# A change to a kernel

A Trainium2 kernel in Tile. Each change is traced through the code before it is run; then its result is given, and at the end why.

## The inputs

From the reference program:

~~~python
D_MODEL = 1024
BATCH = 1
SEQ = 2048
DEPTH = 2
N_A_LAYERS = DEPTH // 2
N_B_LAYERS = DEPTH - N_A_LAYERS
SSM_EXPAND = 2
D_INNER = SSM_EXPAND * D_MODEL
SSM_HEAD_DIM = 64
SSM_HEADS = D_INNER // SSM_HEAD_DIM
SSM_GROUPS = 4
SSM_STATE = 128
CONV_WIDTH = 4
CHUNK = 256
CONV_DIM = D_INNER + 2 * SSM_GROUPS * SSM_STATE
SSM_IN_DIM = D_INNER + CONV_DIM + SSM_HEADS
MLA_HEADS = 16
QK_NOPE = 64
QK_ROPE = 32
V_HEAD = 64
Q_LORA = 384
KV_LORA = 256
ROPE_BASE = 10000.0
Q_BLOCK = 128
MLA_IN_DIM = Q_LORA + MLA_HEADS * V_HEAD
EPS = 1e-6
kernel_name = "yoco_mamba2_mla_hybrid"
~~~

The reference program's inputs, by name, type and shape:

~~~text
x: float32 [1, 2048, 1024]
positions: int32 [1, 2048]
g_pre: float32 [2, 1024]
ssm_w_in: float32 [1, 1024, 5152]
ssm_conv_w: float32 [1, 4, 3072]
ssm_conv_b: float32 [1, 3072]
ssm_dt_bias: float32 [1, 32]
ssm_A_log: float32 [1, 32]
ssm_D: float32 [1, 32]
ssm_g_out: float32 [1, 2048]
ssm_w_out: float32 [1, 2048, 1024]
kv_g_in: float32 [1024]
kv_w_down: float32 [1024, 288]
kv_g_latent: float32 [256]
kv_w_up: float32 [256, 2048]
mla_w_in: float32 [1, 1024, 1408]
mla_g_q: float32 [1, 384]
mla_w_uq: float32 [1, 384, 1536]
mla_w_out: float32 [1, 1024, 1024]
g_final: float32 [1024]
~~~

## The kernel

This version passes the check below. Parts that the changes do not touch are left out, as marked.

~~~python
from contextlib import ExitStack
import numpy as np
import concourse.bass as bass
import concourse.tile as tile
from concourse import mybir
from concourse._compat import with_exitstack
F32 = mybir.dt.float32
F32R = mybir.dt.float32r
BF16 = mybir.dt.bfloat16
I32 = mybir.dt.int32
AF = mybir.ActivationFunctionType
ALU = mybir.AluOpType
AX = mybir.AxisListType
PSUM = bass.MemoryType.PSUM
DRAM = bass.MemoryType.DRAM
P = 128
T = 2048
D = 1024
# ... lines 19 to 21 left out
NH = 16
EPS = 1e-6
TB = 512
NB = T // TB
KD = D // P
NEG = -1.0e30
# ... lines 28 to 33 stand in the diff
CREDIT = (
    (("VT",), ("TV",), ("VT",), ("TV",)),
    (("", "VTVT"), ("", "TTVV"), ("", "TTVV"), ("", "TTVV")),
    (("TT", "", "VVTV"), ("TV", "", "VTTV"), ("TV", "", "TTVV"), ("TTV", "", "TVV")),
    (("T", "", "", "VVTTVTV"), ("T", "V", "", "VTTVTV"), ("T", "V", "V", "TVTTV"), ("TV", "V", "", "TVTVT")),
# ... lines 39 to 48 left out
PACKED = (("ident", P), ("triu", P), ("mask", P), ("g0", KD), ("go", 16), ("cw", 96), ("cb", 24),
          ("g1", KD), ("gk", KD), ("gkl", 2), ("gqs", 3), ("inv", 1),
          ("dtb", H), ("ea", H), ("Dsk", H))
PACK = sum(n for _, n in PACKED)
C1, C2, C3 = 6.28125, 1.93500518798828125e-3, 3.01991598196e-7
class Net:
# ... lines 55 to 58 left out
    def name(self, s):
        self.n += 1
        return f"{s}_{self.n}"
    def t(self, pool, tag, shape, dt=F32, bufs=None):
        return pool.tile(shape, dt, name=self.name(tag), tag=tag, bufs=bufs)
    def mm3(self, out, l_hi, l_lo, r_hi, r_lo, start, stop):
        mm = self.nc.tensor.matmul
        mm(out, l_hi, r_hi, start=start, stop=False)
        mm(out, l_hi, r_lo, start=False, stop=False)
        mm(out, l_lo, r_hi, start=False, stop=stop)
    def split(self, hi, lo, src, scale=None):
        nc = self.nc
        if scale is None:
            nc.scalar.activation(hi, src, AF.Copy)
            nc.vector.tensor_tensor(lo, src, hi.bitcast(F32), ALU.subtract)
# ... lines 74 to 85 stand in the diff
        x = self.t(pool, "rsx", [P, 4])[:, :n]
        v.tensor_scalar(x, ms, EPS, None, ALU.add)
        b = self.t(pool, "rsb", [P, 4], I32)[:, :n]
        v.tensor_scalar(b, x.bitcast(I32), 1, None, ALU.logical_shift_right)
        y = self.t(pool, "rsy", [P, 4], bufs=6)[:, :n]
        v.tensor_scalar(y.bitcast(I32), b, -1, 0x5F3759DF, ALU.mult, ALU.add)
        for _ in range(3):
            s = self.t(pool, "rss", [P, 4])[:, :n]
            v.tensor_tensor(s, y, y, ALU.mult)
            q = self.t(pool, "rsq", [P, 4])[:, :n]
            v.scalar_tensor_tensor(q, x, -0.5, s, ALU.mult, ALU.mult)
            y2 = self.t(pool, "rsy", [P, 4], bufs=6)[:, :n]
            v.scalar_tensor_tensor(y2, q, 1.5, y, ALU.add, ALU.mult)
            y = y2
        return y
    def rows_rms(self, tiles, junk, width):
        nc = self.nc
        ms = self.t(self.sm, "ms", [P, 4])
        for i, (x, j) in enumerate(zip(tiles, junk)):
# ... lines 105 to 112 stand in the diff
    def constants(self, cp):
        nc, a = self.nc, self.a
        self.pack = cp.tile([P, PACK], F32, name="pack")
        self.idb = cp.tile([P, P], BF16, name="idb")
        self.mk = cp.tile([P, 2 * P], BF16, name="mk")
# ... lines 118 to 121 left out
    def layer_constants(self, cp):
        nc, a = self.nc, self.a
        nc.sync.dma_start(self.pack, a["c_pack"])
        wdt = self.t(self.wp, "wraw", [P, TB], bufs=WRAW)
        nc.sync.dma_start(wdt[:, :KD * H].rearrange("p (k c) -> p k c", k=KD),
# ... lines 127 to 134 left out
        self.wdt = cp.tile([P, 2, KD * H], F32R, name="wdt")
        self.split(self.wdt[:, 0, :], self.wdt[:, 1, :], wdt[:, :KD * H])
        nc.vector.tensor_scalar(self.cw, self.cw, 0.5, None, ALU.mult)
        nc.vector.tensor_scalar(self.cb, self.cb, 0.5, None, ALU.mult)
        nc.vector.tensor_scalar(self.gqs, self.gqs, 96.0 ** -0.5, None, ALU.mult)
# ... lines 140 to 142 left out
    def layers(self):
        with ExitStack() as ctx:
            tc = self.tc
            early = ExitStack()
            self.hh = early.enter_context(tc.tile_pool(name="hh", bufs=8, side="right"))
            self.wp = ctx.enter_context(tc.tile_pool(name="wp", bufs=4))
            self.sp = ctx.enter_context(tc.tile_pool(name="sp", bufs=2))
            cp = ctx.enter_context(tc.tile_pool(name="fc", bufs=1))
            self.fd = ctx.enter_context(tc.tile_pool(name="fd", bufs=2, space=DRAM))
            self.mamba(cp)
            self.mla(early)
    def mamba(self, cp):
        nc = self.nc
        self.state = [None] * G
        self.xn, self.xT, self.dtv, self.conv, self.sz, self.yT, self.rr, self.hs = {}, {}, {}, {}, {}, {}, {}, {}
        items = [(b, g) for b in range(NB) for g in range(G)]
        self.load_x(0, self.a["x"][0:TB], 2)
        self.layer_constants(cp)
        for part in (self.prep(0, self.g0), self.steps(0), self.xbc(0, 0), self.zgate(0, 0)):
            for _ in part:
                pass
        for n, (b, g) in enumerate(items):
            parts, total = [], 0
            if n:
                parts.append(self.outp(*items[n - 1]))
                total += 8
            if n + 1 < len(items):
                parts += [self.xbc(*items[n + 1]), self.zgate(*items[n + 1])]
                total += 24
            else:
                parts += [self.mla_gate(0, 0), self.mla_gate(0, 1)]
                total += 16
            if g == G - 2 and b + 1 < NB:
                self.load_x(b + 1, self.a["x"][(b + 1) * TB:(b + 2) * TB])
                parts += [self.prep(b + 1, self.g0), self.steps(b + 1)]
                total += 3
            elif g == G - 2:
                self.load_x(NB, self.h_d[0:TB])
                parts.append(self.prep(NB))
                total += 2
            total = max(total, 24)
            scan, done, step = self.ssd(b, g), 0, 0
# ... lines 185 to 191 stand in the diff
                pass
        self.tail = self.outp(*items[-1])
    def load_x(self, b, src, n=1):
        nc = self.nc
        self.xn[b] = xs = [self.t(self.hh, "h", [P, D], bufs=8) for _ in range(4)]
        for i in range(4):
            nc.sync.dma_start(xs[i], src[i * P:(i + 1) * P, :])
        for m in range(n):
            part = xs[m * 4 // n:(m + 1) * 4 // n]
# ... lines 201 to 215 stand in the diff
        outs = []
        for chans, tag, bufs in (([16 + g, 20 + g], "BC", 4), ([4 * g + j for j in range(4)], "xs", 8)):
            banks = [self.t(self.pp, "mm", [P, TB], bufs=4) for _ in chans]
            for k in range(KD):
                rows = slice(k * P, (k + 1) * P)
                if tag == "BC":
                    both = w_in[rows, DI + DI:DI + DI + 1024].rearrange("p (n q c) -> p n q c", n=2, q=G)
                    with self.tc.high_priority(AHEAD):
                        raw = self.t(self.wp, "wraw", [P, TB], bufs=WRAW)
# ... lines 225 to 236 stand in the diff
                raw = self.t(self.sp, "craw", [P, TB + 3], bufs=2)
                nc.gpsimd.tensor_copy(raw[:, 0:3], self.halo[:, ch, :])
                nc.scalar.activation(raw[:, 3:], banks[i], AF.Copy)
                nc.gpsimd.tensor_copy(self.halo[:, ch, :], raw[:, TB:TB + 3])
                acc = self.t(self.sp, "cacc", [P, TB], bufs=2)
                wk = [self.cw[:, 4 * ch + k:4 * ch + k + 1] for k in range(4)]
                nc.scalar.activation(acc, raw[:, 0:TB], AF.Identity, scale=wk[0], bias=self.cb[:, ch:ch + 1])
                for k in range(1, 4):
                    nc.vector.scalar_tensor_tensor(acc, raw[:, k:k + TB], wk[k], acc, ALU.mult, ALU.add)
                o = self.t(self.sp, tag, [P, TB], bufs=bufs)
                nc.scalar.activation(o, acc, AF.Tanh)
                nc.vector.scalar_tensor_tensor(o, o, 1.0, acc, ALU.add, ALU.mult)
                outs.append(o)
        self.conv[b, g] = outs
    def zgate(self, b, g):
        nc, xT = self.nc, self.xT[b]
        banks = [self.t(self.pp, "mm", [P, TB], bufs=4) for _ in range(4)]
        for k in range(KD):
# ... lines 255 to 261 stand in the diff
        for i in range(4):
            sz = self.t(self.sp, "sz", [P, TB], bufs=5)
            nc.scalar.activation(sz, banks[i], AF.Tanh, scale=0.5)
            nc.vector.scalar_tensor_tensor(sz, sz, 1.0, banks[i], ALU.add, ALU.mult)
            out.append(sz)
        self.sz[b, g] = out
    def outp(self, b, g):
        nc, a, t0 = self.nc, self.a, b * TB
        if g == 0:
            self.hs[b] = [self.t(self.hh, "h", [P, D], bufs=8) for _ in range(4)]
            for i in range(4):
                nc.sync.dma_start(self.hs[b][i], a["x"][t0 + i * P:t0 + (i + 1) * P, :])
        hs, yT, rr = self.hs[b], self.yT.pop((b, g)), self.rr.pop((b, g))
        for n in range(2):
            banks = [self.t(self.pp, "mm", [P, TB], bufs=4) for _ in range(4)]
            for j in range(4):
                r0 = g * 512 + j * P
# ... lines 279 to 285 stand in the diff
            for i in range(4):
                hv = hs[i][:, n * 512:(n + 1) * 512]
                nc.vector.scalar_tensor_tensor(hv, banks[i], rr[:, i:i + 1], hv, ALU.mult, ALU.add)
            yield
        if g == G - 1:
            for i in range(4):
                nc.sync.dma_start(self.h_d[t0 + i * P:t0 + (i + 1) * P, :], hs[i])
                if "dbg_h" in a:
                    nc.sync.dma_start(a["dbg_h"][t0 + i * P:t0 + (i + 1) * P, :], hs[i])
    def steps(self, b):
        nc, v, xT = self.nc, self.nc.vector, self.xT[b]
        ps = self.t(self.pp, "tr", [P, TB], bufs=4)
        for k in range(KD):
            h = slice(k * H, (k + 1) * H)
            self.mm3(ps[0:H, :], self.wdt[:, 0, h], self.wdt[:, 1, h], xT[k][:, 0, :], xT[k][:, 1, :],
                     k == 0, k == KD - 1)
        wk = self.t(self.sp, "big", [P, D], bufs=2)
        rt = self.t(self.sp, "yt", [H, TB], bufs=2)
        nc.scalar.activation(rt, ps[0:H, :], AF.Copy)
        ps = self.t(self.pp, "tr", [P, TB], bufs=4)
        for c in range(4):
            nc.tensor.transpose(ps[:, c * H:(c + 1) * H], rt[:, c * P:(c + 1) * P], self.ident[0:H, 0:H])
        raw, e, q, p, dA, cT = (wk[:, n * P:n * P + P] for n in range(6))
# ... lines 309 to 314 left out
        v.tensor_tensor(v4(raw), v4(ps[:, :P]), b4(self.dtb), ALU.add)
        v.scalar_tensor_tensor(e, raw, -1.0, raw, ALU.mult, ALU.max)
        nc.scalar.activation(e, e, AF.Exp, scale=-1.0)
        v.tensor_scalar(q, e, 2.0, None, ALU.add)
        v.reciprocal(q, q)
        v.tensor_tensor(e, e, q, ALU.mult)
        v.tensor_tensor(q, e, e, ALU.mult)
        v.tensor_scalar(p, q, 2.0 / 17, 2.0 / 15, ALU.mult, ALU.add)
# ... lines 323 to 329 left out
        ps = self.t(self.pp, "tr", [P, TB], bufs=4)
# ... lines 331 to 335 left out
        nc.scalar.activation(ecum, cum, AF.Exp, scale=-1.0)
        nc.scalar.activation(dec, ps[:, P:2 * P], AF.Exp, scale=-1.0)
        v.tensor_tensor(wend, ps[:, P:2 * P], cum, ALU.subtract)
        nc.scalar.activation(wend, wend, AF.Exp, scale=-1.0)
# ... lines 340 to 345 left out
    def ssd(self, b, g):
        nc, v, act = self.nc, self.nc.vector, self.nc.scalar.activation
        dt, cum, ecum, dec, wend, cumT = self.dtv[b]
        BT, CT, *xs = self.conv.pop((b, g))
        szs = self.sz.pop((b, g))
        ms = self.t(self.sm, "ms", [P, 4])
        self.yT[b, g] = []
        def v8(x):
            return x.rearrange("p (h d) -> p h d", h=8)
        for c in range(4):
            s = slice(c * P, (c + 1) * P)
# ... lines 357 to 360 left out
            last = b == NB - 1 and c == 3
            E = self.t(self.sp, "big", [P, D], bufs=2).rearrange("p (h t) -> p h t", h=8)
            nc.sync.dma_start(E.rearrange("p h t -> p (h t)"),
                              cumT[h0:h0 + 8, :].rearrange("h t -> (h t)").partition_broadcast(P))
            pb = self.t(self.pp, "tr", [P, TB], bufs=4)
# ... lines 366 to 368 left out
            act(Bt, pb[:, 0:P], AF.Copy)
            CB = self.t(self.sp, "CB", [P, P], bufs=2)
            v.tensor_tensor(CB, pb[:, P:2 * P], self.triu, ALU.mult)
            for h in range(8):
                v.tensor_scalar(E[:, h, :], E[:, h, :], cum[:, h0 + h:h0 + h + 1], 0.0, ALU.subtract, ALU.max)
            act(E, E, AF.Exp, scale=-1.0)
            v.tensor_tensor(E, E, CB.unsqueeze(1).to_broadcast([P, 8, P]), ALU.mult)
            yield
            px = self.t(self.pp, "tr", [P, TB], bufs=4)
            for j in range(4):
                nc.tensor.transpose(px[:, j * P:(j + 1) * P], xs[j][:, s], self.ident)
            X2 = self.t(self.sp, "X2", [P, 2, TB], bufs=2)
            Xd, Xw = X2[:, 0], X2[:, 1]
            v.tensor_tensor(v8(Xd), v8(px), heads(dt), ALU.mult)
            y = self.t(self.sp, "y", [P, TB], bufs=3)
            for h in range(8):
# ... lines 385 to 390 stand in the diff
                nc.tensor.matmul(yi[:, hc], E[:, h, :], Xd[:, hc], start=True, stop=True)
            v.tensor_tensor(y, y, yi, ALU.add)
            if not first:
                pi = self.t(self.pp, "tr", [P, TB], bufs=4)
                nc.tensor.matmul(pi, CT[:, s], self.state[g], start=True, stop=True)
# ... lines 396 to 401 stand in the diff
                if first:
                    st = self.state[g] = self.t(self.sp, f"st{g}", [P, TB], bufs=1)
                    v.tensor_copy(st, pst)
                else:
                    st = self.state[g]
                    v.tensor_tensor(v8(st), v8(st), heads(dec), ALU.mult)
                    v.tensor_tensor(st, st, pst, ALU.add)
            yield
            v.tensor_tensor(y, y, szs[c], ALU.mult)
            junk = self.t(self.sp, "yt", [P, TB], bufs=2)
            act(junk, y, AF.Square, scale=0.5 * 512.0 ** -0.5, accum_out=ms[:, c:c + 1])
            ps = self.t(self.pp, "tr", [P, TB], bufs=4)
            for j in range(4):
                nc.tensor.transpose(ps[:, j * P:(j + 1) * P], y[:, j * P:(j + 1) * P], self.ident)
            u = self.t(self.sp, "yT", [P, 2, 4, P], F32R, bufs=5)
            self.split(u[:, 0], u[:, 1], ps.rearrange("p (j t) -> p j t", j=4))
            self.yT[b, g].append(u)
            yield
        r = self.rsqrt(self.sm, ms, 4)
        rr = self.t(self.sm, "rr", [P, 4])
# ... lines 422 to 463 stand in the diff
        nc.sync.dma_start(pi, self.a["positions"][b * TB:(b + 1) * TB].partition_broadcast(P))
        ang = self.t(self.sp, "sz", [P, TB], bufs=5)
        v.tensor_copy(ang, pi)
        v.tensor_scalar(ang, ang, self.inv[:, 0:1], None, ALU.mult)
        k = self.t(self.sp, "yt", [P, TB], bufs=2)
        v.tensor_scalar(k, ang, 1.0 / TWO_PI, MAGIC, ALU.mult, ALU.add)
        v.tensor_scalar(k, k, MAGIC, None, ALU.subtract)
        for c in (C1, C2, C3):
            v.scalar_tensor_tensor(ang, k, -c, ang, ALU.mult, ALU.add)
        v.tensor_scalar(ang, ang, PI_LO, -PI_LO, ALU.min, ALU.max)
        cos = self.t(self.sp, "sz", [P, TB], bufs=5)
        v.scalar_tensor_tensor(cos, ang, -1.0, ang, ALU.mult, ALU.max)
        nc.scalar.activation(cos, cos, AF.Sin, scale=-1.0, bias=self.halfpi)
        nc.scalar.activation(ang, ang, AF.Sin)
        return cos, ang
    def rope(self, p1, p2, cos, sin, d1, d2, n, t0):
        nc, v = self.nc, self.nc.vector
        for pa, fa, pb, fb, op, d in ((p1, cos, p2, sin, ALU.subtract, d1), (p1, sin, p2, cos, ALU.add, d2)):
            x = self.t(self.sp, "cacc", [P, TB], bufs=2)
            y = self.t(self.sp, "craw", [P, TB], bufs=2)
            v.tensor_tensor(x[:n], pa[:n], fa[:n], ALU.mult)
            v.tensor_tensor(y[:n], pb[:n], fb[:n], ALU.mult)
            v.tensor_tensor(x[:n], x[:n], y[:n], op)
            u = self.ev()
            self.split(u[:n, 0, :], u[:n, 1, :], x[:n])
            nc.gpsimd.dma_start(d[:, :, t0:t0 + TB], u[:n].bitcast(F32))
    def token_gemm(self, xT, w, width, tag):
        banks = [self.t(self.pp, tag, [P, TB], bufs=4) for _ in range(4)]
        for k in range(KD):
            u = w(k)
# ... lines 494 to 500 stand in the diff
        raw = [self.t(self.sp, "xs", [P, TB], bufs=8) for _ in range(4)]
        for i in range(4):
            nc.scalar.activation(raw[i][:, :total], banks[i][:, :total], AF.Copy)
        nrm = [x[:, :width] for x in raw]
        r = self.rows_rms(nrm, [self.t(self.sp, "yt", [P, D], BF16, bufs=2)[:, :width] for _ in raw], width)
        for i in range(4):
            nc.vector.tensor_scalar(nrm[i], nrm[i], r[:, i:i + 1], None, ALU.mult)
        return nrm, raw
    def turned(self, nrm, gain, place):
        out = []
        for k in range(nrm[0].shape[1] // P):
            ps = self.transposed(nrm, k)
            u = place()
            self.split(u[0], u[1], ps, gain[:, k:k + 1])
            out.append(u)
        return out
    def mla_kv_down(self, b, tables):
        nc, a = self.nc, self.a
        banks = self.token_gemm(
            self.xT[NB + b],
            lambda k: self.wunit(a["kv_w_down"][k * P:(k + 1) * P, :], 288, self.gk[:, k:k + 1]), 288, "mm")
        nrm, raw = self.latent(banks, 256, 288)
        yield
        self.cT = self.turned(nrm, self.gkl,
                              lambda: [self.t(self.sp, "BC", [P, TB], F32R, bufs=4) for _ in range(2)])
        pk = []
        for j in range(2):
            ps = self.t(self.pp, "tr", [P, TB], bufs=4)
            for i in range(4):
                nc.tensor.transpose(ps[0:16, i * P:(i + 1) * P], raw[i][:, 256 + 16 * j:272 + 16 * j], self.ident)
            pk.append(ps)
        self.rope(pk[0], pk[1], *tables, self.kr_d[0:16], self.kr_d[16:32], 16, b * TB)
    def mla_cq(self, b):
        w_in = self.a["mla_w_in"]
        banks = self.token_gemm(
            self.xT[NB + b],
            lambda k: self.wunit(w_in[k * P:(k + 1) * P, 0:384], 384, self.g1[:, k:k + 1]), 384, "tr")
        nrm, _ = self.latent(banks, 384, 384)
        yield
# ... lines 540 to 554 stand in the diff
            sz = self.t(self.sp, "xs", [P, TB], bufs=8)
            nc.scalar.activation(sz, banks[i], AF.Tanh, scale=0.5)
            v.scalar_tensor_tensor(sz, sz, 1.0, banks[i], ALU.add, ALU.mult)
            r0 = n * 512 + i * P
# ... lines 559 to 605 stand in the diff
            self.tc.tile_pool(name="hp", bufs=2, side="right", reuse_waits="tile"))
        self.keys, self.vals, self.quer = {}, {}, {}
        self.load_k(0, 0, NB - 1)
    def load_vq(self):
        self.load_k(0, NB - 1, NB)
        self.load_q(0, 0)
        self.load_v(0, 0)
        self.load_q(0, 1)
        self.load_v(0, 1)
        for n in range(2, NB):
            self.load_q(0, n)
    def load_k(self, h, lo, hi):
        nc, ts = self.nc, slice(lo * TB, hi * TB)
        if lo == 0:
            self.keys[h] = self.t(self.hp, "K", [96, 2, T], F32R, bufs=2)
        nc.gpsimd.dma_start(self.keys[h][0:64, :, ts], self.kn_d[h * 64:(h + 1) * 64, :, ts])
        nc.gpsimd.dma_start(self.keys[h][64:96, :, ts], self.kr_d[:, :, ts])
    def load_v(self, h, half):
        V = self.vals[h, half] = self.t(self.xq, "xT", [P, T // P // 2, P], F32R, bufs=8)
        ts = slice(half * T // 2, (half + 1) * T // 2)
        self.nc.gpsimd.dma_start(V, self.v_d[ts, h * P:(h + 1) * P].rearrange("(k p) d -> p k d", p=P))
    def load_q(self, h, n):
        nc, ts = self.nc, slice(n * TB, (n + 1) * TB)
        Q = self.quer[h, n] = self.t(self.xq, "xT", [96, 2, TB], F32R, bufs=8)
        nc.gpsimd.dma_start(Q[0:64], self.qn_d[h * 64:(h + 1) * 64, :, ts])
        nc.gpsimd.dma_start(Q[64:80], self.q1_d[h * 16:(h + 1) * 16, :, ts])
        nc.gpsimd.dma_start(Q[80:96], self.q2_d[h * 16:(h + 1) * 16, :, ts])
    def load_wo(self, k):
        raw = self.t(self.wo, "wr", [P, 2, TB], bufs=4)
        self.nc.sync.dma_start(raw.rearrange("p n c -> p (n c)"), self.a["mla_w_out"][k * P:(k + 1) * P, :])
        self.wraw.append(raw)
    def attention(self):
        with ExitStack() as ctx:
            self.wo = self.tail.enter_context(self.tc.tile_pool(name="wo", bufs=1, side="right", reuse_waits="tile"))
            self.wraw = []
            sp = ctx.enter_context(self.tc.tile_pool(name="asp", bufs=2, reuse_waits="tile"))
            with self.tc.manual_schedule(engines={mybir.EngineType.PE}):
                self.heads(sp)
    def heads(self, sp):
        nc, v, zs = self.nc, self.nc.vector, []
        for n in range(2):
            z = self.t(sp, f"z{n}", [P, 2, 2 * P], F32R, bufs=1)
            v.memset(z[:, :, 0:P].bitcast(F32), 0.0)
            zs.append(z)
        keys, vals, quer = self.keys, self.vals, self.quer
        def cuts(kv):
            out, at = [], 0
            while at < kv:
                w = min(TB, kv - at)
                if kv - at == TB + P:
                    w = 384
                out.append((at, max(w, 256)))
                at += w
            return out
        def scores(h, qb, st):
            if h + 1 < NH:
                if qb == 2:
                    self.load_k(h + 1, 0, NB)
# ... lines 664 to 667 left out
            Q, K = quer.pop((h, qb)), keys[h]
            late = []
            for j in range(4):
                qs = slice(j * P, (j + 1) * P)
                parts = cuts(qb * TB + (j + 1) * P)
                nb = len(parts)
                mx = self.t(sp, "mx", [P, 4], bufs=4)
                banks = []
                for n, (c0, w) in enumerate(parts):
                    if late:
                        late.pop(0)()
                    s = self.t(self.pp, "mm", [P, TB], bufs=4)
                    ks = slice(c0, c0 + w)
                    self.mm3(s[:, :w], Q[:, 0, qs], Q[:, 1, qs], K[:, 0, ks], K[:, 1, ks], True, n < nb - 1)
                    if n == nb - 1:
                        if qb == j == 0:
                            nc.tensor.matmul(s[:, 0:w], self.idb, self.mk, start=False, stop=True)
                        else:
                            nc.tensor.matmul(s[:, w - P:w], self.idb, self.mk[:, 0:P], start=False, stop=True)
                    v.tensor_reduce(mx[:, n:n + 1], s[:, :w], AX.X, ALU.max)
                    banks.append((s, w))
                    yield CREDIT[qb][j][n]
# ... lines 690 to 692 left out
                sm = self.t(sp, "sm", [P, 4], bufs=4)
                st["P"].append(p)
                def exp(n, j=j, nb=nb, parts=parts, banks=banks, nm=nm, p=p, sm=sm):
                    s, w = banks[n]
                    x = self.t(sp, "Pr", [P, TB], bufs=NP)
                    nc.scalar.activation(x[:, :w], s[:, :w], AF.Exp, bias=nm, accum_out=sm[:, n:n + 1])
                    for c in range(0, w, P):
                        p[(parts[n][0] + c) // P] = x[:, c:c + P]
                    if n == nb - 1:
                        v.tensor_reduce(sums[h][:, 4 * qb + j:4 * qb + j + 1], sm[:, :nb], AX.X, ALU.add)
                late += [lambda n=n, f=exp: f(n) for n in range(nb)]
            for f in late:
                f()
        def turn(h, qb, kb, st):
            jj = max(kb - 4 * qb, 0)
            pt = self.t(self.pp, "tr", [P, TB], bufs=4)
            for j in range(jj, 4):
                nc.tensor.transpose(pt[:, j * P:(j + 1) * P], st["P"][j][kb], self.ident)
            c = slice(jj * P, TB)
            if jj == 3:
                zs.append(zs.pop(0))
                u = zs[0]
                self.split(u[:, 0, P:], u[:, 1, P:], pt[:, c])
                return u, slice(2 * P, TB)
            u = self.t(sp, "PTs", [P, 2, TB], F32R, bufs=5)
            self.split(u[:, 0, c], u[:, 1, c], pt[:, c])
# ... lines 719 to 762 left out
        step = 0
# ... lines 764 to 771 left out
    def back(self):
        nc, a, v, hp = self.nc, self.a, self.nc.vector, self.hp
        with ExitStack() as ctx:
            sp = ctx.enter_context(self.tc.tile_pool(name="bsp", bufs=2, reuse_waits="tile"))
            self.sp = sp
            W = []
            def weights(k):
# ... lines 779 to 783 left out
                hi, lo = W[k][:, :, 0], W[k][:, :, 1]
# ... lines 785 to 807 left out
            def bank(n):
                return self.t(self.pp, ("mm", "tr")[n], [P, TB], bufs=4)
# ... lines 810 to 812 left out
            def residual(h, ps, n):
                hv = h[:, n * 512:(n + 1) * 512]
                v.tensor_tensor(hv, hv, ps, ALU.add)
            def final(b, tiles, at):
                r = self.rows_rms(tiles, [self.t(sp, "junk", [P, D], BF16, bufs=2) for _ in tiles], D)
                for i, h in enumerate(tiles):
                    r0 = b * TB + (at + i) * P
                    v.scalar_tensor_tensor(h, h, r[:, i:i + 1], gf, ALU.mult, ALU.mult)
                    nc.sync.dma_start(a["out"][r0:r0 + P, :], h)
            def rows(b):
                hs = [self.t(sp, "h", [P, D], bufs=5) for _ in range(4)]
                for i in range(4):
                    r0 = b * TB + i * P
                    nc.sync.dma_start(hs[i], self.h_d[r0:r0 + P, :])
                return hs
            banks = {(n, i): bank(n) for n in range(2) for i in range(4)}
            for k in range(KD):
                weights(k)
                u = gated(0, k)
                for n in range(2):
                    for i in range(4):
                        products(banks[n, i], u, k, i, n)
                if k == 2:
                    gf = sp.tile([P, D], F32, name="gf")
                    nc.sync.dma_start(gf, a["g_final"].partition_broadcast(P))
            hs = rows(0)
            for b in range(1, NB):
                oT = []
                for n in range(2):
                    for i in range(4):
                        residual(hs[i], banks[n, i], n)
# ... lines 844 to 846 left out
                final(b - 1, hs, 0)
                oT += [gated(b, k) for k in range(6, KD)]
                hs = rows(b)
                if b < NB - 1:
                    for n in range(2):
                        for i in range(4):
                            banks[n, i] = bank(n)
                        for k in range(KD):
                            for i in range(4):
                                products(banks[n, i], oT[k], k, i, n)
            for i in range(4):
                for n in range(2):
                    ps = bank(n)
                    for k in range(KD):
                        products(ps, oT[k], k, i, n)
                    residual(hs[i], ps, n)
                final(NB - 1, hs[i:i + 1], i)
    def run(self):
        tc = self.tc
        with ExitStack() as whole:
            cp = whole.enter_context(tc.tile_pool(name="const", bufs=1))
            dp = whole.enter_context(tc.tile_pool(name="dram", bufs=1, space=DRAM))
            self.pp = whole.enter_context(tc.tile_pool(name="pp", bufs=4, space=PSUM))
            self.sm = whole.enter_context(tc.tile_pool(name="sm", bufs=4))
            self.constants(cp)
            self.h_d = dp.tile([T, D], F32, name="h_d")
            self.gate_d = dp.tile([D, T], F32, name="gate_d")
            self.o_d = dp.tile([D, T], F32, name="o_d")
            self.ri_d = dp.tile([NH, T], F32, name="ri_d")
            self.qn_d = dp.tile([1024, 2, T], F32, name="qn_d")
            self.q1_d = dp.tile([256, 2, T], F32, name="q1_d")
            self.q2_d = dp.tile([256, 2, T], F32, name="q2_d")
            self.kn_d = dp.tile([1024, 2, T], F32, name="kn_d")
# ... lines 880 to 885 left out
            self.tail.close()
def layout(x, positions, g_pre, ssm_w_in, ssm_conv_w, ssm_conv_b, ssm_dt_bias, ssm_A_log, ssm_D,
           ssm_g_out, ssm_w_out, kv_g_in, kv_w_down, kv_g_latent, kv_w_up, mla_w_in, mla_g_q,
           mla_w_uq, mla_w_out, g_final):
# ... lines 890 to 892 left out
    up = np.asarray(kv_w_up).reshape(256, NH, 2, 64)
    uq = np.asarray(mla_w_uq)[0].reshape(384, NH, 96)
    pack = {
# ... lines 896 to 899 left out
        "g0": cols(g_pre[0]), "g1": cols(g_pre[1]), "go": cols(ssm_g_out[0]),
        "cw": np.asarray(ssm_conv_w)[0].reshape(4, 24, P).transpose(2, 1, 0).reshape(P, 96),
        "cb": cols(ssm_conv_b[0]), "gk": cols(kv_g_in), "gkl": cols(kv_g_latent), "gqs": cols(mla_g_q[0]),
# ... lines 903 to 930 left out
~~~

## The check

Each version is built for the chip and then run in the instruction-level simulator with its race detector on. The run must end, and the outputs must be finite and agree with the reference within bounds. A version can fail by a data race, a semaphore race, a deadlock, NaN or inf, wrong values, a read of memory that it has not written, or a refusal by the build. The simulator fills memory that was never written with NaN and refuses most reads of bytes that still belong to an earlier tile. Tile gives a tile its slot at its first write; tiles of one tag take their slots in the order in which the code first writes them, while other ready work may be reordered; a deadlock over slots is found when the kernel is built.

## Change 1, to the kernel above

~~~diff
--- before.py
+++ after.py
@@ -28,6 +28,7 @@
 WRAW = 3
 WSP = 6
 AHEAD = 10
+UPS = (0, 1, 2, 3, 4, 6, 5)
 NP = 24
 LAG = 20
 DEPTH = 2
@@ -74,12 +75,17 @@
         else:
             nc.scalar.activation(hi, src, AF.Copy, scale=scale)
             nc.vector.scalar_tensor_tensor(lo, src, scale, hi.bitcast(F32), ALU.mult, ALU.subtract)
-    def wunit(self, src, n, scale=None):
+    def wunit(self, src, n, scale=None, late=False):
         with self.tc.high_priority(AHEAD):
-            raw = self.t(self.wp, "wraw", [P, TB], bufs=WRAW)
+            raw = self.t(self.sp, "y", [P, TB], bufs=3) if late else self.t(self.wp, "wraw", [P, TB], bufs=WRAW)
             self.nc.sync.dma_start(raw[:, :n], src)
-            w = self.t(self.wp, "wsp", [P, 2, TB], F32R, bufs=WSP)
-            self.split(w[:, 0, :n], w[:, 1, :n], raw[:, :n], scale)
+            if late:
+                self.turn = not getattr(self, "turn", False)
+                w = [self.t(self.sp, f"st{2 * self.turn + i}", [P, TB], F32R, bufs=1) for i in range(2)]
+            else:
+                u = self.t(self.wp, "wsp", [P, 2, TB], F32R, bufs=WSP)
+                w = [u[:, i, :] for i in range(2)]
+            self.split(w[0][:, :n], w[1][:, :n], raw[:, :n], scale)
         return w
     def rsqrt(self, pool, ms, n):
         v = self.nc.vector
@@ -105,8 +111,8 @@
             nc.scalar.activation(j, x, AF.Square, scale=float(width) ** -0.5,
                                  accum_out=ms[:, i:i + 1])
         return self.rsqrt(self.sm, ms[:, :len(tiles)], len(tiles))
-    def transposed(self, tiles, k):
-        ps = self.t(self.pp, "tr", [P, TB], bufs=4)
+    def transposed(self, tiles, k, tag="tr"):
+        ps = self.t(self.pp, tag, [P, TB], bufs=4)
         for i, x in enumerate(tiles):
             self.nc.tensor.transpose(ps[:, i * P:(i + 1) * P], x[:, k * P:(k + 1) * P], self.ident)
         return ps
@@ -185,7 +191,7 @@
             for part in parts:
                 for _ in part:
                     step += 1
-                    while done * total < 12 * step and done < 12:
+                    while done * total < 20 * step and done < 20:
                         next(scan, None)
                         done += 1
             for _ in scan:
@@ -201,15 +207,15 @@
             r = self.rows_rms(part, [self.t(self.sp, "yt", [P, D], BF16, bufs=2) for _ in part], D)
             for i, x in enumerate(part):
                 nc.vector.tensor_scalar(x, x, r[:, i:i + 1], None, ALU.mult)
-    def prep(self, b, gain=None):
+    def prep(self, b, gain=None, tag="tr", each=4):
         xs = self.xn.pop(b)
         self.xT[b] = []
         for k in range(KD):
-            ps = self.transposed(xs, k)
+            ps = self.transposed(xs, k, tag)
             u = self.t(self.xq, "xT", [P, 2, TB], F32R, bufs=8)
             self.split(u[:, 0, :], u[:, 1, :], ps, None if gain is None else gain[:, k:k + 1])
             self.xT[b].append(u)
-            if k % 4 == 3:
+            if k % each == each - 1:
                 yield
     def xbc(self, b, g):
         nc, w_in, xT = self.nc, self.a["ssm_w_in"], self.xT[b]
@@ -225,12 +231,13 @@
                         nc.sync.dma_start(raw[:, :256].rearrange("p (n c) -> p n c", n=2),
                                           both[:, :, g, :])
                         w = self.t(self.wp, "wsp", [P, 2, TB], F32R, bufs=WSP)
-                        self.split(w[:, 0, :256], w[:, 1, :256], raw[:, :256])
+                        w = [w[:, n, :256] for n in range(2)]
+                        self.split(*w, raw[:, :256])
                 else:
                     w = self.wunit(w_in[rows, DI + g * 512:DI + (g + 1) * 512], 512)
                 for i in range(len(chans)):
                     s = slice(i * P, (i + 1) * P)
-                    self.mm3(banks[i], w[:, 0, s], w[:, 1, s], xT[k][:, 0, :], xT[k][:, 1, :],
+                    self.mm3(banks[i], w[0][:, s], w[1][:, s], xT[k][:, 0, :], xT[k][:, 1, :],
                              k == 0, k == KD - 1)
                 yield
             for i, ch in enumerate(chans):
@@ -255,7 +262,7 @@
             w = self.wunit(self.a["ssm_w_in"][k * P:(k + 1) * P, g * 512:(g + 1) * 512], 512)
             for i in range(4):
                 s = slice(i * P, (i + 1) * P)
-                self.mm3(banks[i], xT[k][:, 0, s], xT[k][:, 1, s], w[:, 0, :], w[:, 1, :],
+                self.mm3(banks[i], xT[k][:, 0, s], xT[k][:, 1, s], *w,
                          k == 0, k == KD - 1)
             yield
         out = []
@@ -279,7 +286,7 @@
                 w = self.wunit(a["ssm_w_out"][r0:r0 + P, n * 512:(n + 1) * 512], 512,
                                self.go[:, 4 * g + j:4 * g + j + 1])
                 for i in range(4):
-                    self.mm3(banks[i], yT[i][:, 0, j, :], yT[i][:, 1, j, :], w[:, 0, :], w[:, 1, :],
+                    self.mm3(banks[i], yT[i][:, 0, j, :], yT[i][:, 1, j, :], *w,
                              j == 0, j == 3)
                 if j < 3:
                     yield
@@ -385,6 +392,7 @@
                 hc = slice(h * 64, (h + 1) * 64)
                 act(Xw[:, hc], px[:, hc], AF.Copy, scale=wend[:, h0 + h:h0 + h + 1])
                 act(y[:, hc], px[:, hc], AF.Copy, scale=self.Dsk[:, g * 8 + h:g * 8 + h + 1])
+            yield
             yi = self.t(self.pp, "tr", [P, TB], bufs=4)
             for h in range(8):
                 hc = slice(h * 64, (h + 1) * 64)
@@ -396,6 +404,7 @@
                 t = self.t(self.sp, "yt", [P, TB], bufs=2)
                 v.tensor_tensor(v8(t), v8(pi), heads(ecum), ALU.mult)
                 v.tensor_tensor(y, y, t, ALU.add)
+            yield
             if not last:
                 pst = self.t(self.pp, "tr", [P, TB], bufs=4)
                 nc.tensor.matmul(pst, Bt, Xw, start=True, stop=True)
@@ -422,42 +431,53 @@
         v.tensor_scalar(rr, r, 0.5, None, ALU.mult)
         self.rr[b, g] = rr
     def ev(self):
-        self.evs = (getattr(self, "evs", 0) + 1) % 3
-        tag, bufs = (("big", 2), ("yT", 5), ("X2", 2))[self.evs]
+        self.evs = self.evs[1:] + self.evs[:1]
+        tag = self.evs[0]
+        bufs = 5 if tag == "yT" else 2
         return self.t(self.sp, tag, [P, 2, TB], F32R, bufs=bufs)
     def mla(self, early):
-        def all_of(part):
-            for _ in part:
-                pass
+        def go(part, n=99):
+            for _ in range(n):
+                if next(part, self) is self:
+                    break
         for b in range(NB):
-            xT = NB + b
-            if b + 1 < NB:
-                self.load_x(xT + 1, self.h_d[(b + 1) * TB:(b + 2) * TB])
+            last = b == NB - 1
+            if not last:
+                self.load_x(NB + b + 1, self.h_d[(b + 1) * TB:(b + 2) * TB])
             tables = self.rope_tables(b)
+            self.evs = ["big", "X2"] if b == 0 else ["big", "yT", "X2"]
             kv = self.mla_kv_down(b, tables)
-            next(kv)
-            if b == 0:
-                all_of(self.tail)
+            go(kv, 1)
             cq = self.mla_cq(b)
-            next(cq)
-            all_of(kv)
-            all_of(cq)
-            if b:
-                all_of(self.mla_gate(b, 0))
-            if 0 < b < NB - 1:
-                all_of(self.mla_gate(b, 1))
-            after = iter(())
-            if b + 1 < NB:
-                self.xT.pop(xT)
-                after = self.prep(xT + 1)
-            for _ in self.mla_up(b, tables):
-                next(after, None)
-            all_of(after)
+            go(cq, 1)
+            go(kv)
+            self.qT = []
+            up = self.mla_up(b, tables)
+            main = self.mla_gate(b, 0) if b else self.tail
+            for n in range(8):
+                go(main, 1)
+                go(up, 2)
+                if n == 2 and b:
+                    go(cq)
+            go(main)
+            go(cq)
+            self.evs = ["big", "yT", "X2"]
+            main = self.mla_gate(b, 1) if b else iter(())
+            after = iter(()) if last else self.prep(NB + b + 1, None, "mm" if b else "tr", 1)
+            for n in range(8):
+                go(main, 1)
+                go(up, 1)
+                if not last:
+                    go(after, 1)
+                elif n == 2:
+                    self.load_vq()
+            go(main)
+            go(up)
+            go(after)
+            self.xT.pop(NB + b)
             if b == NB - 2:
                 early.close()
                 self.open_heads()
-        all_of(self.mla_gate(NB - 1, 1))
-        self.load_vq()
     def rope_tables(self, b):
         nc, v = self.nc, self.nc.vector
         pi = self.t(self.sp, "yt", [P, TB], I32, bufs=2)
@@ -494,7 +514,7 @@
             for i in range(4):
                 s = slice(i * P, (i + 1) * P)
                 self.mm3(banks[i][:, :width], xT[k][:, 0, s], xT[k][:, 1, s],
-                         u[:, 0, :width], u[:, 1, :width], k == 0, k == KD - 1)
+                         u[0][:, :width], u[1][:, :width], k == 0, k == KD - 1)
         return banks
     def latent(self, banks, width, total):
         nc = self.nc
@@ -540,15 +560,15 @@
         def place():
             u = self.t(self.sp, "yT", [P, 2, TB], F32R, bufs=5)
             return u[:, 0, :], u[:, 1, :]
-        self.qT = self.turned(nrm, self.gqs, place)
+        self.qT += self.turned(nrm, self.gqs, place)
     def mla_gate(self, b, n):
         nc, v, xT, t0, c0 = self.nc, self.nc.vector, self.xT[NB + b], b * TB, 384 + n * 512
         banks = [self.t(self.pp, "mm" if n == 0 or b == 0 else "tr", [P, TB], bufs=4) for _ in range(4)]
         for k in range(KD):
-            u = self.wunit(self.a["mla_w_in"][k * P:(k + 1) * P, c0:c0 + 512], 512, self.g1[:, k:k + 1])
+            u = self.wunit(self.a["mla_w_in"][k * P:(k + 1) * P, c0:c0 + 512], 512, self.g1[:, k:k + 1], b > 0)
             for i in range(4):
                 s = slice(i * P, (i + 1) * P)
-                self.mm3(banks[i], u[:, 0, s], u[:, 1, s], xT[k][:, 0, :], xT[k][:, 1, :], k == 0, k == KD - 1)
+                self.mm3(banks[i], u[0][:, s], u[1][:, s], xT[k][:, 0, :], xT[k][:, 1, :], k == 0, k == KD - 1)
             if k < KD - 1:
                 yield
         for i in range(4):
@@ -559,47 +579,50 @@
             (nc.sync if b == NB - 1 else nc.gpsimd).dma_start(self.gate_d[r0:r0 + P, t0:t0 + TB], sz)
         yield
     def mla_up(self, b, tables):
-        nc, a, cT, qT, t0 = self.nc, self.a, self.cT, self.qT, b * TB
-        def bank(tag="mm"):
+        nc, a, cT, t0 = self.nc, self.a, self.cT, b * TB
+        def bank(tag):
             return self.t(self.pp, tag, [P, TB], bufs=4)
-        def chan(xT, u, i, tag="mm"):
+        def chan(xT, u, i, tag):
             ps, s = bank(tag), slice(i * P, (i + 1) * P)
             for k, x in enumerate(xT):
-                self.mm3(ps, u[k][:, 0, s], u[k][:, 1, s], x[0], x[1], k == 0, k == len(xT) - 1)
+                self.mm3(ps, u[k][0][:, s], u[k][1][:, s], x[0], x[1], k == 0, k == len(xT) - 1)
             return ps
         def out(ps, d):
             u = self.ev()
             self.split(u[:, 0, :], u[:, 1, :], ps)
             nc.gpsimd.dma_start(d[:, :, t0:t0 + TB], u.bitcast(F32))
         def groups():
-            for n in range(4):
-                yield n, [self.wunit(a["kv_w_up"][k * P:(k + 1) * P, n * 512:(n + 1) * 512], 512) for k in range(2)]
-            for n in (2, 0, 1):
-                yield 4 + n, [self.wunit(a["mla_w_uq"][k * P:(k + 1) * P, n * 512:(n + 1) * 512], 512)
-                              for k in range(3)]
+            for n in UPS:
+                if n < 4:
+                    yield n, [self.wunit(a["kv_w_up"][k * P:(k + 1) * P, n * 512:(n + 1) * 512], 512)
+                              for k in range(2)]
+                else:
+                    c = (n - 4) * 512
+                    yield n, [self.wunit(a["mla_w_uq"][k * P:(k + 1) * P, c:c + 512], 512) for k in range(3)]
         todo = groups()
         ahead = next(todo)
         while ahead:
             (n, w), ahead = ahead, next(todo, None)
+            qT = self.qT
             for i in range(2 if n == 6 else 4):
                 r0 = n % 2 * 512 + i * P
                 if n < 2:
-                    out(chan(cT, w, i), self.kn_d[r0:r0 + P])
+                    out(chan(cT, w, i, "tr"), self.kn_d[r0:r0 + P])
                 elif n < 4:
-                    ps, s = bank(), slice(i * P, (i + 1) * P)
+                    ps, s = bank("tr"), slice(i * P, (i + 1) * P)
                     for k in range(2):
-                        self.mm3(ps, cT[k][0][:, s], cT[k][1][:, s], w[k][:, 0, :], w[k][:, 1, :], k == 0, k == 1)
+                        self.mm3(ps, cT[k][0][:, s], cT[k][1][:, s], *w[k], k == 0, k == 1)
                     u = self.ev().rearrange("p a b -> p (a b)")
                     uv = u.rearrange("p (h s d) -> p h s d", h=8, s=2)
                     self.split(uv[:, :, 0, :], uv[:, :, 1, :], ps.rearrange("p (h d) -> p h d", h=8))
                     c0 = (n - 2) * 1024
                     nc.gpsimd.dma_start(self.v_d[t0 + i * P:t0 + (i + 1) * P, c0:c0 + 1024], u.bitcast(F32))
                 elif n < 6:
-                    out(chan(qT, w, i), self.qn_d[r0:r0 + P])
+                    out(chan(qT, w, i, "mm"), self.qn_d[r0:r0 + P])
                 else:
-                    self.rope(chan(qT, w, i, "tr"), chan(qT, w, i + 2, "tr"), *tables, self.q1_d[i * P:(i + 1) * P],
+                    self.rope(chan(qT, w, i, "mm"), chan(qT, w, i + 2, "mm"), *tables, self.q1_d[i * P:(i + 1) * P],
                               self.q2_d[i * P:(i + 1) * P], P, t0)
-            yield
+                yield
     def open_heads(self):
         self.tail = ExitStack()
         self.hp = self.tail.enter_context(
~~~

### Trace

1. The diff, hunk by hunk.
 - Constant `UPS = (0, 1, 2, 3, 4, 6, 5)`.
 - `wunit`: a `late` path takes raw from `y` (3 slots) and hi/lo from `st0`..`st3` (1 slot each). Every path now returns a two-item list.
 - `transposed` and `prep` take a PSUM tag; `prep` also takes a yield spacing.
 - `mamba` paces 20 scan steps instead of 12. `xbc`, `zgate`, `outp` and `token_gemm` index `w[0]`, `w[1]` or pass `*w`.
 - `ssd` gains two yields per chunk.
 - `ev` rotates a list of tags. `mla` is rewritten to interleave tail, gate, up-projection, cq, prep and `load_vq`.
 - `mla_cq` extends `self.qT`. `mla_gate` uses late weights for b > 0.
 - `mla_up` follows `UPS`, reads `self.qT` per group, uses `tr` for groups 0-3 and `mm` for 4-6, and yields once per `i`.

2. Weight shapes. Ordinary: `u[:, i, :]` is [128, 512]. `zgate` and `outp` pass `*w` with n = 512, the full width. `xbc` rebuilds `w = [w[:, n, :256] for n in range(2)]` and slices `w[0][:, s]` with s up to 256. kv-down slices to 288, cq to 384. All widths match what `split` wrote.

3. Late weights. `self.turn` goes False to True, so the first unit takes `st2`,`st3` and the next `st0`,`st1`. Are the scan states still alive? The last state reader is `nc.tensor.matmul(pi, CT[:, s], self.state[g], ...)` in `ssd(3, 3)`, traced before `mla`, and late units start at b = 1. F32 and F32R tiles here have the same size. Each gate unit is consumed by its own k before the pair returns two units later. The `y` raw tiles are likewise free of the scan. This closes.

4. `ssd` yields. Per chunk: the old three, plus one after the `Xw`/`y` loop and one before `if not last`, so 5 x 4 = 20, matching `20 * step`. Does a `tr` bank span a new yield? `px` is read fully by `v8(px)` and the two `act` lines before the first new yield; `yi` and `pi` are read before the second. X2 and E cross a yield, with 2 slots each; `steps` takes one `big`, which fits beside a live E. Closed by those reads.

5. `wsp` (6 slots) at b = 0, where the tail also draws from it. Groups 0-2 hold 2 current + 2 ahead, plus one tail unit: 5. During group 3, the ahead group 4 has 3 units: 2 + 3 + 1 tail unit = 6. The tail has 8 yields (4 per n), so its last unit is at n = 7, before group 4 begins. Then 3 + 3 = 6. At b > 0 the gate is late. No seventh live tile arises.

6. Other slots. At b = 0 the tail still holds four `yT` tiles, and `self.evs = ["big", "X2"]` keeps `ev` off that tag; `go(cq)` takes the three qT tiles only after `go(main)`. `xs`: kv raw 4 + cq raw 4 = 8, and kv's are released in `go(kv)`. For b > 0, cq is finished at n = 2, before gate 0 writes its `xs` tiles at n = 7.

7. PSUM banks. First loop: main holds four `mm`, while up and cq use `tr`. Second loop, b > 0: gate 1 holds four `tr`, while up and `prep` use `mm`. At b = 0, `prep` uses `tr`, up uses `mm`, and no gate runs. Each side has its own four banks, so no tag needs more than four held.

8. qT. `self.qT = []` precedes up; `self.qT += self.turned(...)` fills it at n = 2 (b > 0) or after the first loop (b = 0). Where does up first need it? The first loop asks for 8 x 2 = 16 yields. Groups 0, 1, 2, 3 give four each, so up stops at the last yield of group 3. Group 4 then reads `qT = self.qT` with all three tiles present. This closes.

9. `prep` in the second loop. xT has 8 slots; for b > 0, `go(main, 1)` traces gate unit k before `go(after, 1)` traces tile k, so each slot's last reader precedes its next writer. `early.close()` at b = 2 comes after `go(after)`, when the last x tiles have been read.

10. `load_vq` at b = 3, where it now runs inside the loop: `elif n == 2: self.load_vq()`. What has up written by then? Second-loop yields run group 4: n = 0 gives i = 0, n = 1 gives i = 1, n = 2 gives i = 2. Group 4, i = 3 comes at n = 3. Group 6 comes at n = 4 and 5, group 5 at n = 6 and 7 and in the closing `go(up)`.

11. Reads in `load_vq` against those writes:
 - `load_k(0, 3, 4)`: `kn_d[0:64]` from group 0, and `kr_d` from `go(kv)`. Written.
 - `load_v(0, half)`: `v_d` columns 0:128 from group 2. Written.
 - `load_q(0, 0..2)`: earlier blocks b = 0..2, complete.
 - `load_q(0, 3)`: `Q[0:64]` reads `qn_d[0:64, :, 1536:2048]`, written by group 4, i = 0 (rows 0:128). Written.
 - The same call: `nc.gpsimd.dma_start(Q[64:80], self.q1_d[h * 16:(h + 1) * 16, :, ts])` reads `q1_d[0:16, :, 1536:2048]`, and the next line reads `q2_d[0:16, :, 1536:2048]`. The only printed writer is `self.rope(... self.q1_d[i * P:(i + 1) * P], self.q2_d[...], P, t0)` in group 6, with t0 = 1536 at b = 3. That is traced at n = 4, two trips later.

12. Could the framework place the rope write first? Dependencies come from traced order, so the load is the earlier access and the rope store becomes a write after a read, which waits for the load. Its slot is the sixth of the new xT tiles, freed by gate k = 5; that does delay the load, but the store still waits for it. The read therefore precedes the write on every schedule. The old order ran `load_vq` after everything.

13. Does that delay form a cycle? `load_q(0, 3)` waits for gate 1, k = 0..5, whose inputs are xT, `st` and `y` tiles. None of these depends on the rope stores that wait for this load or on the `ev` slots that those stores hold. The stores merely wait, so no deadlock follows from the printed lines.

14. What the read returns. `q1_d` and `q2_d` are DRAM tiles of a pool opened once in `run`, so those bytes belong to no earlier tile and no stale-owner refusal applies. They were never written and hold NaN. `Q[64:96]` for head 0, block 3 carries NaN into `mm3` for its scores, then `tensor_reduce`, `Exp` and the output. A finite wrong value is not possible, and the load and store are ordered, so it is no race.

15. Weighing. Slots, banks and shapes hold in the printed lines. The one certain fault is the early `load_vq`: block 3 of head 0's rotary queries is loaded before group 6 writes it. The cause is a read of unwritten DRAM, and the expected symptom is NaN on the way through the score matmuls. A direct report of the unwritten read is the nearest alternative.

Verdict before the run: it produces NaN or inf (chance of passing: 4 in 100).

### Result

The version produced NaN or inf.

~~~text
NonfiniteError: q1_d_74 has 16384 nan elements, 100%
~~~

## Trying a fix

Steps 10 and 11 found it: `load_vq` at `n == 2` precedes group 6. The 16384 NaN elements of `q1_d_74` are the 16 x 2 x 512 of `load_q(0, 3)`. Moving the call to `n == 5` puts both rope groups first.

~~~diff
--- before.py
+++ after.py
@@ -470,5 +470,5 @@
                 if not last:
                     go(after, 1)
-                elif n == 2:
+                elif n == 5:
                     self.load_vq()
             go(main)
~~~

Group 4 is traced at n = 0 to 3 and group 6 at 4 and 5, so every row that head 0 loads is written earlier. The six new `xT` tiles take slots whose last gate readers, k = 0 to 5, are then traced too. Group 5 writes only rows 512 and up. A slot or value fault that the NaN hid is the remaining risk, judged small. Chance of passing: 90 in 100.

The patched version passed the check.

The passing run confirms that the patch cures the fault; it was not run on a chip. The try's "both rope groups" is wrong: of the groups of `mla_up`, group 6 alone calls `rope`, for i = 0 and 1; the other call, in `mla_kv_down`, is traced in `go(kv)` before either loop. The patch traces the loads three trips later. By the code, `n == 4` would already put the rows that head 0 reads first. No hunk was tested alone.

## Why change 1 failed

The deciding rule is Tile's: dependencies follow the traced order, so a read traced ahead of its writer gets the old bytes, and here, where those DRAM bytes were never written, the check's NaN fill exposes them. Before the change, `self.load_vq()` followed every block's `mla_up`, whatever the order of its groups. A chip would be harmed too: by the code order it would load whatever that DRAM held (not run).

The trace in hindsight. The verdict was right, by the real cause. Steps 10 and 11 decided it, and recounted, both hold. Step 15 put the "expected symptom" as "NaN on the way through the score matmuls"; the message instead names `q1_d_74`, the load's source, so the check stopped there. Step 14's path through `mm3`, `tensor_reduce` and `Exp` to the output was likewise not reached. Step 13 is settled as far as the build: a program was produced and ran to the NaN. The patched version's pass shows that no slot or bank fault of the kind weighed in steps 3 to 9 fails the check with the load at n = 5; it does not confirm each count. The trace named no second fault, and none appeared.

To carry over. When a load moves into an interleaved generator loop, count the yields up to its trip and check that each row range it reads has already been traced as written, especially when a tuple such as `UPS` sets the writers' order.
